# A change to a kernel

A Trainium2 kernel in raw Bass for eight cores. Each change is traced through the code before it is run; then its result is given, and at the end why.

## The inputs

From the reference program:

~~~python
D_MODEL = 1024
BATCH = 4
SEQ = 8192
DEPTH = 1
MLA_HEADS = 8
MLA_Q_LORA = 256
MLA_KV_LORA = 128
MLA_NOPE = 64
MLA_ROPE = 32
MLA_V = 64
SWA_HEADS = 8
SWA_KV_HEADS = 2
SWA_HEAD_DIM = 64
WINDOW = 128
BLOCK = 128
REL_BUCKETS = 32
REL_MAX_DIST = 128
ROPE_THETA = 10000.0
EPS = 1e-6
MLA_WIDTH = MLA_HEADS * MLA_V
SWA_WIDTH = SWA_HEADS * SWA_HEAD_DIM
MIX_WIDTH = MLA_WIDTH + SWA_WIDTH
IN_SPLITS = (MLA_Q_LORA, MLA_KV_LORA, MLA_ROPE,
             SWA_HEADS * SWA_HEAD_DIM, SWA_KV_HEADS * SWA_HEAD_DIM, SWA_KV_HEADS * SWA_HEAD_DIM,
             MIX_WIDTH)
IN_WIDTH = sum(IN_SPLITS)
def setup_inputs(seed: int = 0) -> dict:
    key = jax.random.key(seed)
    ks = jax.random.split(key, 16)
    f32 = jnp.float32
    x = jax.random.normal(ks[0], (BATCH, SEQ, D_MODEL), f32)
    offset = jax.random.randint(ks[1], (BATCH, 1), 0, 1024, dtype=jnp.int32)
    positions = (offset + jnp.arange(SEQ, dtype=jnp.int32)[None, :]).astype(jnp.int32)
    norm_gain = 1.0 + 0.05 * jax.random.normal(ks[2], (DEPTH, D_MODEL), f32)
    w_in = jax.random.normal(ks[3], (DEPTH, D_MODEL, IN_WIDTH), f32) * D_MODEL ** -0.5
    q_a_norm = 1.0 + 0.05 * jax.random.normal(ks[4], (DEPTH, MLA_Q_LORA), f32)
    w_q_b = jax.random.normal(ks[5], (DEPTH, MLA_Q_LORA, MLA_HEADS * (MLA_NOPE + MLA_ROPE)), f32) * MLA_Q_LORA ** -0.5
    kv_a_norm = 1.0 + 0.05 * jax.random.normal(ks[6], (DEPTH, MLA_KV_LORA), f32)
    w_kv_b = jax.random.normal(ks[7], (DEPTH, MLA_KV_LORA, MLA_HEADS * (MLA_NOPE + MLA_V)), f32) * MLA_KV_LORA ** -0.5
    sinks = jax.random.normal(ks[8], (DEPTH, SWA_HEADS), f32)
    rel_bias = 0.5 * jax.random.normal(ks[9], (REL_BUCKETS, SWA_HEADS), f32)
    w_out = jax.random.normal(ks[10], (DEPTH, MIX_WIDTH, D_MODEL), f32) * MIX_WIDTH ** -0.5
    final_norm = 1.0 + 0.05 * jax.random.normal(ks[11], (D_MODEL,), f32)
    return {"x": x, "positions": positions, "norm_gain": norm_gain, "w_in": w_in,
            "q_a_norm": q_a_norm, "w_q_b": w_q_b, "kv_a_norm": kv_a_norm, "w_kv_b": w_kv_b,
            "sinks": sinks, "rel_bias": rel_bias, "w_out": w_out, "final_norm": final_norm}
~~~

## The kernel

This version passes the check below. Parts that the changes do not touch are left out, as marked.

~~~python
import math
from contextlib import ExitStack
import numpy as np
import concourse.bass as bass
import concourse.mybir as mybir
from concourse.bass_utils import run_bass_kernel_spmd
F32 = mybir.dt.float32
BF16 = mybir.dt.bfloat16
I32 = mybir.dt.int32
AF = mybir.ActivationFunctionType
ALU = mybir.AluOpType
D_MODEL = 1024
# ... lines 13 to 17 left out
SBUF_END = 229376
# ... lines 19 to 25 left out
    def wait_ge(self, sem, v):
        if v > self.passed.get(sem.name, 0):
            self.passed[sem.name] = v
            self.e.wait_ge(sem, v)
def t5_thresholds():
    n = np.arange(0, 512)
    nf = np.maximum(n, 1).astype(np.float32)
    large = 16 + (np.log(nf / np.float32(16)) / np.float32(math.log(128 / 16)) * np.float32(16)).astype(np.int32)
    large = np.minimum(large, 31)
    b = np.where(n < 16, n, large)
    return [int(np.min(n[b >= k])) for k in range(1, 32)]
def step_plan(NSL):
    NT = 2 * NSL
    out = []
    seq = [0]
    def put(t, *entry):
        seq[0] += 1
        out.append((t, seq[0], entry))
    put(-60, "sq", 0, 0), put(-60, "sq", 0, 1), put(-60, "sq", 0, 2), put(-60, "sq", 0, 3)
    put(-40, "ss", 0), put(-39, "rs", 0)
    for kc in range(8):
# ... lines 47 to 49 left out
    base0 = 0.0
    for j in range(NSL + 1):
        a, o = 2 * j, 2 * j + 1
        groups = []
        if j < NSL:
            base = [("kv", a), ("kr", a), ("ks", a)]
# ... lines 56 to 58 left out
            for h in range(8):
# ... lines 60 to 62 left out
                if h in (3, 5, 7):
                    base += [("qs", j, h // 2)]
            costs = [{"kvss": 1, "qss": 2, "qh": 2}.get(b[0], 8) for b in base]
            tot, acc = sum(costs), 0
            for b, c in zip(base, costs):
                groups.append((acc / tot, b, c))
                acc += c
            if a + 2 < NT:
                groups.append((0.5, ("ss", a + 2), 8))
# ... lines 72 to 78 stand in the diff
            for n in range(8):
                f0 = 0.04 + 0.90 * n / 8
                groups.append((f0, ("sc", j - 1, n // 2, n % 2, 0), 1))
                groups.append((f0 + 0.02, ("sc", j - 1, n // 2, n % 2, 1), 1))
                groups.append((f0 + 0.13, ("pv", j - 1, n // 2, n % 2), 2))
        groups.sort(key=lambda g: g[0])
        L = sum(g[2] for g in groups)
        acc = base0
# ... lines 87 to 91 left out
        for b, t in done.items():
            if b[0] == "kvss":
                put(t + 8, "kvn", b[1])
            elif b[0] == "qss":
                put(t + 8, "qn", b[1])
            elif b[0] == "gate":
                put(t + 9, "sg", b[1], b[2])
            elif b[0] == "pv":
                put(t + 3, "yr", b[1], b[2], b[3])
                put(t + 10, "y", b[1], b[2], b[3])
            elif b[0] == "ss":
                put(t + 1, "rs", b[1])
# ... lines 104 to 111 stand in the diff
                put(base0 + (0.60 + 0.04 * k) * L, "sq", o + 2, k)
            t0 = max(base0 + 0.74 * L, done[("ss", a + 2)] + 9)
            for kc in range(8):
                put(t0 + 3 * kc, "h", a + 2, kc)
            t0 = max(t0 + 25, done[("ss", o + 2)] + 9)
            for kc in range(8):
                put(t0 + 3 * kc, "h", o + 2, kc)
        base0 = acc
# ... lines 120 to 127 left out
    for pos, en in enumerate(plan):
        if en[0] in GROUPS:
# ... lines 130 to 144 left out
def build(S):
    NSL = S // 1024
    NT = 2 * NSL
    TO = NSL * 512
    NB = max(1, NT // 4)
    SCALE = float((64 + 32) ** -0.5)
    nc = bass.Bass("TRN2", target_bir_lowering=False)
    def din(name, shape, dt=F32):
# ... lines 153 to 165 stand in the diff
    w3g_in = din("w3g", [128, 8 * 1024])
# ... lines 167 to 174 stand in the diff
    g_dram = nc.dram_tensor("g_spill", [NSL, 128, 8, 512], BF16, kind="Internal").ap()
    kr_dram = nc.dram_tensor("kr_spill", [32, S], BF16, kind="Internal").ap()
    tab_dram = nc.dram_tensor("tab_spill", [NT, 64, 512], F32, kind="Internal").ap()
    uid = [0]
    def SB(name, shape, dt, off):
        assert off % 32 == 0, (name, off)
        nb = int(np.prod(shape[1:])) * (2 if dt == BF16 else 4)
        assert SBUF_BASE <= off and off + nb <= SBUF_END, (name, off, nb)
        uid[0] += 1
        return nc.alloc_sbuf_tensor_at("%s_%d" % (name, uid[0]), list(shape), dt, offset=off)
    class Arena:
# ... lines 186 to 188 left out
        def get(self, name, shape, dt):
            nb = int(np.prod(shape[1:])) * (2 if dt == BF16 else 4)
            nb = (nb + 31) // 32 * 32
            t = SB(name, shape, dt, self.p)
            self.p += nb
            assert self.p <= self.end, (name, self.p, self.end)
            return t
    with ExitStack() as st:
        PSX = [st.enter_context(nc.psum_tensor("psx%d" % i, [128, 1024], F32)) for i in range(4)]
        def bank(i):
            return PSX[i // 2][:, (i % 2) * 512:(i % 2) * 512 + 512]
# ... lines 200 to 215 stand in the diff
        WKV = ca.get("wkv", [128, 1024], BF16)
        KVN = ca.get("kvn", [128, S], BF16)
        A0 = ca.p
        XT = [ca.get("xt%d" % i, [128, 8, 512], F32) for i in range(2)]
# ... lines 220 to 222 left out
        WA = ca.get("wa", [128, 8, 448], BF16)
        W2 = ca.get("w2", [128, 8, 256], BF16)
        WQ = ca.get("wq", [128, 2, 1024], BF16)
        B0 = ca.p
        W3Q = ca.get("w3q", [128, 8, 512], BF16)
        W3G = ca.get("w3g", [128, 8, 1024], BF16)
# ... lines 229 to 235 stand in the diff
        EB = ca.get("eb", [128, 2, 8, 128], F32)
        tmp_off = ca.p
# ... lines 238 to 240 left out
        GT = [ca.get("gt%d" % i, [128, 512], F32) for i in range(2)]
        YS = ca.get("ys", [128, 4, 128], BF16)
        RS = ca.get("rs", [128, 512], F32)
        TABO = ca.get("tabo", [128, 512], F32)
        TABX = ca.get("tabx", [128, 512], F32)
        T2 = ca.get("t2", [32, 512], F32)
        SQ2 = ca.get("sq2", [128, 2, 512], BF16)
        RS2 = ca.get("rs2", [128, 512], F32)
# ... lines 249 to 251 left out
        POSF = ta.get("posf", [128, 512], F32)
        ANG = ta.get("ang", [128, 512], F32)
        KI = ta.get("ki", [128, 512], I32)
        KF = ta.get("kf", [128, 512], F32)
        COS = ta.get("cos", [128, 512], F32)
        SIN = ta.get("sin", [128, 512], F32)
# ... lines 258 to 272 stand in the diff
        pa = Arena(A0, B0)
        KT = [pa.get("kt%d" % i, [128, S], BF16) for i in range(2)]
        VP = pa.get("vp", [128, S // 128, 3, 64], BF16)
        PT = [pa.get("pt%d" % i, [128, 2, 512], BF16) for i in range(3)]
        QR = [pa.get("qr%d" % i, [128, 2, 512], BF16) for i in range(4)]
        pb = Arena(B0, SBUF_END)
        YT = pb.get("yt", [128, 4, TO], BF16)
        WO = pb.get("wo", [128, 8, 1024], BF16)
# ... lines 281 to 285 left out
        JNK = pb.get("jnk", [128, 1024], BF16)
        RC = pb.get("rc", [128, 512], F32)
        s_cin = sem("const_loaded")
        s_const = sem("pool_const_made")
        s_wa = sem("wa_loaded")
        s_w2 = sem("w2_loaded")
        s_w3q = sem("w3q_loaded")
        s_w3g = sem("w3g_loaded")
# ... lines 294 to 300 stand in the diff
        s_tabo = sem("own_table_loaded")
        s_tabx = sem("other_table_loaded")
        s_esk = sem("exp_sinks_made")
        s_gqs = sem("query_gain_made")
# ... lines 305 to 310 stand in the diff
        s_rs = sem("rs_made")
        s_h = sem("h_piece_made")
# ... lines 313 to 317 left out
        s_vs1 = sem("vs_ones_set")
# ... lines 319 to 327 left out
        s_vp1 = sem("vp_ones_made")
        s_ql = [sem("q%d_loaded" % i) for i in range(4)]
        s_gl = [sem("g%d_loaded" % i) for i in range(2)]
        s_xo = [sem("xo%d_loaded" % i) for i in range(2)]
# ... lines 332 to 348 left out
        for en in plan:
# ... lines 350 to 357 left out
        for en in plan:
# ... lines 359 to 362 left out
        def bank_of(*en):
            return bank(where[en][0])
        def filled(*en):
            return gi[en] + 1
# ... lines 367 to 413 left out
        ff, of = {}, {}
# ... lines 415 to 426 left out
        def op_read(b, hf):
            return of[("op", b // 4, b % 4, hf)] + 1
# ... lines 429 to 446 stand in the diff
                    e.dma_start(out=tab_dram[4 * b + g, 0:32, :], in_=COS[32 * g:32 * g + 32, :]).then_inc(s_tabst[b], 16)
                    e.dma_start(out=tab_dram[4 * b + g, 32:64, :], in_=SIN[32 * g:32 * g + 32, :]).then_inc(s_tabst[b], 16)
# ... lines 449 to 462 left out
            for en in plan:
                k = en[0]
                if k == "h" and en[2] == 7 and en[1] + 2 < NT:
                    n = en[1] + 2
                    q.wait_ge(s_h, hidx[en] + 1)
                    e.dma_start(out=XT[n % 2][:].rearrange("p k t -> p (k t)"), in_=xt_in[n]).then_inc(s_x[n % 2], 16)
# ... lines 469 to 538 left out
        def pe_prog(e):
# ... lines 540 to 546 left out
            for en in plan:
# ... lines 548 to 601 left out
                elif k == "pv":
# ... lines 603 to 606 left out
                    q.wait_ge(s_vs1, 3 if j < 2 else 4)
                    for t in range(2):
# ... lines 609 to 618 stand in the diff
            def filler(en):
                if en[0] != "op":
                    b = bank(6 + ff[en] % 2) if en[1] < 3 else bank(7)
                    q.wait_ge(s_fr, ff[en] - (1 if en[1] < 3 else 0))
                if en[0] == "kn":
                    p, t = en[1], en[2]
                    q.wait_ge(s_wkv, 16)
                    e.matmul(b, lhsT=WKV[:, 128 * p:128 * p + 128], rhs=KVN[:, t * 512:(t + 1) * 512], start=True, stop=True).then_inc(s_ff, 1)
# ... lines 627 to 633 left out
                else:
# ... lines 635 to 638 left out
                    if j < NSL - 1:
                        q.wait_ge(s_rr, of[en[:4]])
                        q.wait_ge(s_fr, ff[("v", 2, NT - 1)] + 1)
# ... lines 642 to 667 left out
            for k in range(NS):
# ... lines 669 to 676 left out
                q.wait_ge(s_vp1, 2)
# ... lines 678 to 689 left out
        def act_prog(e):
            q = Eng(e)
            def sins(b):
# ... lines 693 to 712 stand in the diff
                    n = en[1]
                    q.wait_ge(s_fill, filled("ss", n))
                    if n >= 1:
                        q.wait_ge(s_h, 8 * n)
                    e.activation(out=RS[:], in_=bank_of("ss", n), func=AF.Ln, bias=EPSC[:, 0:1], scale=1.0 / D_MODEL).then_inc(free_sem("ss", n), 1)
                    q.wait_ge(free_sem("ss", n), freed("ss", n))
                    e.activation(out=RS[:], in_=RS[:], func=AF.Exp, scale=-0.5).then_inc(s_rs, 1)
                elif k == "rope":
                    sins(en[1])
                elif k in ("kv", "ql"):
                    i = en[2] if k == "ql" else 0
                    q.wait_ge(s_fill, filled(*en))
                    c = sq2cnt[en]
                    prev = [p_ for p_ in gi if p_[0] in ("kvss", "qss") and gi[p_] < gi[en]]
                    if prev:
                        q.wait_ge(s_fill, filled(*prev[-1]))
                    e.activation(out=SQ2[:, i, :], in_=bank_of(*en), func=AF.Square).then_inc(s_sq2, 1)
                elif k in ("kvss", "qss"):
                    r = rs2idx[en]
                    q.wait_ge(s_fill, filled(*en))
# ... lines 733 to 736 left out
                    e.activation(out=RS2[:], in_=bank_of(*en), func=AF.Ln, bias=EPSC[:, 0:1], scale=1.0 / (128 if k == "kvss" else 256)).then_inc(free_sem(*en), 1)
                    q.wait_ge(free_sem(*en), freed(*en))
                    e.activation(out=RS2[:], in_=RS2[:], func=AF.Exp, scale=-0.5).then_inc(s_rs2, 1)
# ... lines 740 to 745 left out
                elif k == "gate":
# ... lines 747 to 755 left out
                    T = GT[c % 2]
                    e.activation(out=T[:], in_=bank_of(*en), func=AF.Exp, scale=-1.0).then_inc(s_gact, 1)
                    q.wait_ge(s_gact, 3 * c + 1)
                    e.activation(out=T[:], in_=T[:], func=AF.Ln, bias=ONEC[:, 0:1]).then_inc(s_gact, 1)
                    q.wait_ge(s_gact, 3 * c + 2)
                    e.activation(out=T[:], in_=T[:], func=AF.Exp, scale=-1.0).then_inc(s_gact, 1)
                elif k == "sc":
                    j, i, g, t = en[1:]
                    c = 2 * (8 * j + 2 * i + g) + t
                    q.wait_ge(s_fill, filled(*en))
# ... lines 766 to 770 left out
                    e.activation(out=PX[c % 2][:], in_=bank_of(*en), func=AF.Exp).then_inc(free_sem(*en), 1)
                elif k == "yr":
# ... lines 773 to 775 left out
                    q.wait_ge(s_srow, c + 1)
                    e.activation(out=RCS[r, :], in_=RCS[r, :], func=AF.Ln).then_inc(s_srln, 1)
# ... lines 778 to 785 stand in the diff
            def out_norm(b):
                q.wait_ge(s_rr, op_read(b, 1))
                r = b % 2
                if b >= 2:
# ... lines 790 to 794 left out
                e.activation(out=SS4[:, r, 1:2], in_=SS4[:, r, 0:1], func=AF.Ln, bias=EPSC[:, 0:1], scale=1.0 / D_MODEL).then_inc(s_oss, 1)
                q.wait_ge(s_oss, 3 * b + 2)
                e.activation(out=SS4[:, r, 2:3], in_=SS4[:, r, 1:2], func=AF.Exp, scale=-0.5).then_inc(s_oss, 1)
            q.wait_ge(s_fill, max(filled("qh", NSL - 1, 7), filled("vs", NT - 1), filled("ql", NSL - 1, 1)))
            for k in range(NS):
# ... lines 800 to 805 left out
                e.activation(out=PT[k % 3][:, :, 0:w], in_=PSX[k % 2][:].rearrange("p (a b) -> p a b", a=2)[:, :, 0:w], func=AF.Exp).then_inc(s_exp, 1)
# ... lines 807 to 812 left out
        def dve_prog(e):
# ... lines 814 to 827 stand in the diff
                e.tensor_copy(out=KF[:], in_=KI[:]).then_inc(s_rope, 1)
                q.wait_ge(s_rope, n + 4)
                e.scalar_tensor_tensor(out=ANG[:], in0=KF[:], scalar=-C1, in1=ANG[:], op0=ALU.mult, op1=ALU.add).then_inc(s_rope, 1)
                q.wait_ge(s_rope, n + 5)
                e.scalar_tensor_tensor(out=ANG[:], in0=KF[:], scalar=-C2, in1=ANG[:], op0=ALU.mult, op1=ALU.add).then_inc(s_rope, 1)
                q.wait_ge(s_rope, n + 6)
                e.tensor_scalar(out=KF[:], in0=ANG[:], scalar1=math.pi, scalar2=-TWO_PI, op0=ALU.is_gt, op1=ALU.mult).then_inc(s_rope, 1)
                q.wait_ge(s_rope, n + 7)
                e.tensor_tensor(out=ANG[:], in0=ANG[:], in1=KF[:], op=ALU.add).then_inc(s_rope, 1)
                q.wait_ge(s_rope, n + 8)
                e.tensor_scalar(out=KF[:], in0=ANG[:], scalar1=-math.pi, scalar2=TWO_PI, op0=ALU.is_lt, op1=ALU.mult).then_inc(s_rope, 1)
                q.wait_ge(s_rope, n + 9)
                e.tensor_tensor(out=ANG[:], in0=ANG[:], in1=KF[:], op=ALU.add).then_inc(s_rope, 1)
                q.wait_ge(s_rope, n + 10)
                e.tensor_scalar(out=ANG[:], in0=ANG[:], scalar1=3.14159, scalar2=-3.14159, op0=ALU.min, op1=ALU.max).then_inc(s_rope, 1)
                q.wait_ge(s_rope, n + 11)
                e.tensor_scalar(out=KF[:], in0=ANG[:], scalar1=-1.0, scalar2=None, op0=ALU.mult).then_inc(s_rope, 1)
                q.wait_ge(s_rope, n + 12)
                e.tensor_tensor(out=KF[:], in0=KF[:], in1=ANG[:], op=ALU.max).then_inc(s_rope, 1)
            rope(0)
            e.memset(TABO[0:64, :], 1.0)
            for en in plan:
# ... lines 850 to 856 stand in the diff
                        if n >= 4:
                            q.wait_ge(s_fill, filled("gate", n // 2 - 2, 3))
                            q.wait_ge(s_fill, filled("qs", n // 2 - 2, 3))
                    else:
                        H = HX
                        if n >= 3:
                            q.wait_ge(s_fill, filled("vs", n - 2))
                            q.wait_ge(s_fill, filled("ks", n - 2))
# ... lines 865 to 870 stand in the diff
                    if n % 2 == 0:
                        T = TABO
                        q.wait_ge(s_tabo, 16 * (n // 2 + 1))
                    else:
                        T = TABX
# ... lines 876 to 879 left out
                    e.tensor_tensor(out=TABX[0:32, :], in0=b[64:96, :], in1=T[64:96, :], op=ALU.mult).then_inc(s_kr1, 1)
                    e.tensor_tensor(out=T2[:], in0=b[96:128, :], in1=T[96:128, :], op=ALU.mult).then_inc(free_sem(*en), 1)
# ... lines 882 to 885 left out
                elif k == "ks":
                    n = en[1]
                    j = n // 2
                    q.wait_ge(s_fill, filled(*en))
                    if j >= 2:
                        q.wait_ge(s_fill, filled("sc", j - 2, 3, 1, 1))
                    e.tensor_copy(out=KS[j % 2][:, (n % 2) * 512:(n % 2) * 512 + 512], in_=bank_of(*en)).then_inc(free_sem(*en), 1)
                elif k == "vs":
                    n = en[1]
                    j = n // 2
                    q.wait_ge(s_fill, filled(*en))
                    if j >= 2:
# ... lines 898 to 904 stand in the diff
                                  in_=bank_of(*en).rearrange("p (w g d) -> p w g d", w=4, g=2)).then_inc(free_sem(*en), 1)
# ... lines 906 to 912 stand in the diff
                    q.wait_ge(s_rs2, rs2idx[("qss", j)])
                    q.wait_ge(s_gqs, 1)
                    if j >= 1:
                        q.wait_ge(s_fill, filled("qh", j - 1, 7))
                    for i in range(2):
                        e.scalar_tensor_tensor(out=QN[:, i, :], in0=bank_of("ql", j, i), scalar=GQS[:, i:i + 1], in1=RS2[:],
                                               op0=ALU.mult, op1=ALU.mult).then_inc(free_sem("ql", j, i), 1)
                elif k == "qh":
                    j, h = en[1], en[2]
                    q.wait_ge(s_fill, filled(*en))
# ... lines 923 to 925 left out
                    e.tensor_tensor(out=QST[:, h, :], in0=bank_of(*en), in1=TABO[:], op=ALU.mult).then_inc(free_sem(*en), 1)
                elif k == "sg":
                    j, gt = en[1], en[2]
                    c = 8 * j + (gt + 4) % 8
                    q.wait_ge(s_gact, 3 * c + 3)
                    if j == 0:
                        q.wait_ge(s_fill, filled("eb", 7))
                    if j >= 2:
                        q.wait_ge(s_gd[j % 2], 16 * (j // 2))
                    ge = ("gate", j, gt)
                    e.tensor_tensor(out=SG[j % 2][:, gt, :], in0=bank_of(*ge), in1=GT[c % 2][:], op=ALU.mult).then_inc(free_sem(*ge), 1)
                elif k == "pv":
# ... lines 938 to 940 left out
                    q.wait_ge(s_fill, filled(*en))
                    q.wait_ge(s_esk, 1)
# ... lines 943 to 949 left out
                    e.tensor_tensor(out=RCS[r, :].rearrange("p (a b) -> p a b", a=4), in0=bank_of(*en)[r, :].rearrange("p (a b) -> p a b", a=4),
                                    in1=ESK[r, 4 * g:4 * g + 4].unsqueeze(2).to_broadcast([64, 4, 128]), op=ALU.add).then_inc(s_srow, 1)
                elif k == "y":
# ... lines 953 to 960 left out
                    e.tensor_tensor(out=YS[ro, :, :], in0=bank_of(*pe_)[ro, :].rearrange("p (a b) -> p a b", a=4),
                                    in1=RCS[r, :].rearrange("p (a b) -> p a b", a=4), op=ALU.mult).then_inc(free_sem(*pe_), 1)
# ... lines 963 to 1010 left out
            for k in range(NS):
# ... lines 1012 to 1023 left out
                if s == 4 * j + 3:
# ... lines 1025 to 1031 left out
                    e.tensor_tensor(out=YT[vr, p, j * 512:(j + 1) * 512], in0=acc[vr, :], in1=RC[sr, :], op=ALU.mult).then_inc(s_yn, 1)
# ... lines 1033 to 1040 left out
        def pool_prog(e):
# ... lines 1042 to 1046 left out
            e.memset(ONES[:], 1.0).then_inc(s_const, 1)
            e.memset(VS[0][:, :, 1, :], 1.0).then_inc(s_vs1, 1)
            e.memset(VS[1][:, :, 1, :], 1.0).then_inc(s_vs1, 1)
            e.dma_start(out=W2[:].rearrange("p k c -> p (k c)"), in_=w2_in).then_inc(s_w2, 16)
            e.dma_start(out=W3Q[:].rearrange("p k c -> p (k c)"), in_=w3q_in).then_inc(s_w3q, 16)
# ... lines 1052 to 1094 stand in the diff
                e.tensor_tensor(out=EB[:, t, :, :], in0=EB[:, t, :, :], in1=TM[t][:].unsqueeze(1).to_broadcast([128, 8, 128]), op=ALU.mult).then_inc(s_ebm, 1)
            q.wait_ge(s_ebm, 2)
            for b in range(NB):
                q.wait_ge(s_tabst[b], 128)
            for en in plan:
                if en[0] == "sc":
# ... lines 1101 to 1103 left out
                    if c >= 4:
                        pc = c // 2 - 2
                        q.wait_ge(s_fill, filled("pv", pc // 8, pc % 8 // 2, pc % 2))
                    e.tensor_tensor(out=PS[c % 4][:], in0=PX[c % 2][:], in1=EB[:, t, 4 * g:4 * g + 4, :].rearrange("p a b -> p (a b)"),
                                    op=ALU.mult).then_inc(s_pp, 1)
            q.wait_ge(s_qd, 16 * NSL)
# ... lines 1110 to 1116 stand in the diff
            for b in range(8):
                q.wait_ge(s_free[b], uses[b])
# ... lines 1119 to 1129 left out
def prep_inputs(inputs, B, S):
    NSL = S // 1024
    NT = S // 512
    x = np.asarray(inputs["x"], np.float32)
    pos = np.asarray(inputs["positions"], np.int32)
# ... lines 1135 to 1139 left out
    wa = kmajor(np.concatenate([w_in[:, 256:384], kr, kr[:, 16:32], kr[:, 0:16], w_in[:, 928:1056], w_in[:, 1056:1184]], axis=1))
    w2 = kmajor(w_in[:, 0:256])
# ... lines 1142 to 1145 left out
    w3q = kmajor(w_in[:, 416 + swa_order])
    w3g = kmajor(np.concatenate([w_in[:, 1184:1184 + 512], w_in[:, 1184 + 512 + swa_order]], axis=1))
    wqb = np.asarray(inputs["w_q_b"], np.float32)[0]
# ... lines 1149 to 1152 left out
    wq = kmajor(wqb[:, np.array(cols)])
    wkvb = np.asarray(inputs["w_kv_b"], np.float32)[0].reshape(128, 8, 128)
# ... lines 1155 to 1173 stand in the diff
        xb = np.zeros((S, D_MODEL), np.float32)
        pt = np.zeros((S,), np.int32)
        xo = np.zeros((NSL * 512, D_MODEL), np.float32)
        for j in range(NSL):
            for k, blk in enumerate(token_blocks(j, p)):
                r = j * 1024 + k * 128
                if blk >= 0:
                    xb[r:r + 128] = x[b, blk * 128:(blk + 1) * 128]
# ... lines 1182 to 1194 stand in the diff
    NSL = S // 1024
    out = np.zeros((B, S, D_MODEL), np.float32)
    for c in range(2 * B):
        b, p = c // 2, c % 2
        oc = np.asarray(results[c]["out"])
# ... lines 1200 to 1212 left out
~~~

## The check

Each version is built for the chip and then run in the instruction-level simulator with its race detector on. The run must end, and the outputs must be finite and agree with the reference within bounds. A version can fail by a data race, a semaphore race, a deadlock, NaN or inf, wrong values, a read of memory that it has not written, or a refusal by the build. The simulator fills memory that was never written with NaN and refuses most reads of bytes that still belong to an earlier tile.

## Change 1, to the kernel above

~~~diff
--- before.py
+++ after.py
@@ -72,7 +72,7 @@
                 groups.append((0.86, ("ss", o + 2), 8))
         if j == 0:
             for k in range(8):
-                groups.append((0.15 + 0.1 * k, ("eb", k), 6))
+                groups.append((0.80 + 0.02 * k, ("eb", k), 3))
         if j >= 1:
             for n in range(8):
                 groups.append((0.01 + 0.065 * n if n < 4 else (0.30 + (0.10 if j < NSL else 0.16) * (n - 4)), ("gate", j - 1, (n + 4) % 8), 8))
@@ -104,8 +104,9 @@
         if j == 0:
             for kc in range(8):
                 put(done[("ss", 1)] + 8 + kc, "h", 1, kc)
+            put(base0 + 50, "ind", 0), put(base0 + 55, "ind", 1)
             for b in range(1, max(1, NT // 4)):
-                put(base0 + 20 + 20 * b, "rope", b)
+                put(base0 + 10 + 30 * b, "rope", b)
         if j < NSL and a + 2 < NT:
             for k in range(4):
                 put(base0 + (0.28 + 0.04 * k) * L, "sq", a + 2, k)
@@ -153,13 +154,9 @@
         return nc.dram_tensor(name, list(shape), dt, kind="ExternalInput").ap()
     xt_in = din("xt", [NT, 128, 4096])
     x_own = din("x_own", [TO, D_MODEL])
-    pos_in = din("pos", [NT, 512], I32)
-    pos_bias = din("pos_bias", [1, 256], I32)
-    valid_in = din("valid", [128, 1])
-    consts_in = din("consts", [128, 8])
-    g1_in = din("g1", [128, 8])
-    gq_in = din("gq", [128, 2])
-    gk_in = din("gk", [128, 1])
+    pos_in = din("pos", [NB, 128, 512], I32)
+    cpack_in = din("cpack", [128, 48])
+    ipack_in = din("ipack", [128, 288], I32)
     wa_in = din("wa", [128, 8 * 448])
     w2_in = din("w2", [128, 8 * 256])
     w3q_in = din("w3q", [128, 8 * 512])
@@ -167,8 +164,6 @@
     wq_in = din("wq", [128, 2 * 1024])
     wkv_in = din("wkv", [128, 1024])
     wo_in = din("wo", [128, 8 * 1024])
-    sinks_in = din("sinks", [1, 8])
-    rbp_in = din("rbp", [33, 8])
     fg_in = din("fg", [1, D_MODEL])
     out_d = nc.dram_tensor("out", [TO, D_MODEL], F32, kind="ExternalOutput").ap()
     q_dram = nc.dram_tensor("q_spill", [NSL, 128, 8, 512], BF16, kind="Internal").ap()
@@ -200,16 +195,15 @@
         def sem(name):
             return st.enter_context(nc.semaphore(name))
         ca = Arena(SBUF_BASE, SBUF_END)
-        CONSTS = ca.get("consts", [128, 8], F32)
-        G1 = ca.get("g1", [128, 8], F32)
-        GQ = ca.get("gq", [128, 2], F32)
+        CPACK = ca.get("cpack", [128, 48], F32)
+        FREQ, SIGN, THR = CPACK[:, 0:1], CPACK[:, 1:2], CPACK[:, 2:3]
+        G1, GQ, GK, VALID = CPACK[:, 8:16], CPACK[:, 16:18], CPACK[:, 18:19], CPACK[:, 19:20]
+        SINKS, RBA, RBB = CPACK[:, 24:32], CPACK[:, 32:40], CPACK[:, 40:48]
         GQS = ca.get("gqs", [128, 2], F32)
-        GK = ca.get("gk", [128, 1], F32)
         EPSC = ca.get("eps", [128, 1], F32)
         PIH = ca.get("pih", [128, 1], F32)
         ONEC = ca.get("onec", [128, 1], F32)
         ESK = ca.get("esk", [128, 8], F32)
-        VALID = ca.get("valid", [128, 1], F32)
         SS4 = ca.get("ss4", [128, 2, 4], F32)
         ONES = ca.get("ones", [128, 128], BF16)
         TRI = ca.get("tri", [128, 128], BF16)
@@ -229,7 +223,7 @@
         HO = [ca.get("ho%d" % i, [128, 8, 512], BF16) for i in range(2)]
         sg_off = ca.p
         SG = [ca.get("sg%d" % i, [128, 8, 512], BF16) for i in range(2)]
-        IND = [SB("ind%d" % i, [96, 32, 128], BF16, sg_off + i * 8192) for i in range(2)]
+        IND = [SB("ind%d" % i, [128, 32, 128], BF16, sg_off + i * 8192) for i in range(2)]
         QS = [ca.get("qs%d" % i, [128, 4, 512], BF16) for i in range(2)]
         KS = [ca.get("ks%d" % i, [128, 1024], BF16) for i in range(2)]
         VS = [ca.get("vs%d" % i, [128, 8, 3, 64], BF16) for i in range(2)]
@@ -258,15 +252,11 @@
         POSI = SB("posi", [128, NB, 512], I32, sg_off - 8192)
         ea = Arena(ca.p, SBUF_END)
         pb_off = ea.p
-        PB = ea.get("pb", [96, 256], I32)
-        PBF = ea.get("pbf", [96, 256], F32)
-        PQT = ea.get("pqt", [96, 128], F32)
-        RBA = ea.get("rba", [96, 8], F32)
-        RBB = ea.get("rbb", [96, 8], F32)
-        RHI = ea.get("rhi", [96, 8], BF16)
-        RMI = ea.get("rmi", [96, 8], BF16)
-        RLO = ea.get("rlo", [96, 8], BF16)
-        D96 = ea.get("d96", [96, 8], BF16)
+        IPACK = ea.get("ipack", [128, 288], I32)
+        PBF = ea.get("pbf", [128, 288], F32)
+        PQT = ea.get("pqt", [128, 32], F32)
+        RBD = ea.get("rbd", [128, 8], F32)
+        DSP = ea.get("dsp", [128, 3, 8], BF16)
         TI = ea.get("ti", [128, 128], I32)
         TF = ea.get("tf", [128, 128], F32)
         TM = [SB("tm%d" % t, [128, 128], F32, pb_off + t * 512) for t in range(2)]
@@ -294,7 +284,8 @@
         s_wq = sem("wq_loaded")
         s_wkv = sem("wkv_loaded")
         s_wo = sem("wo_loaded")
-        s_posi = sem("positions_loaded")
+        s_posi = [sem("positions%d_loaded" % b) for b in range(NB)]
+        s_cpk = sem("const_pack_loaded")
         s_rope = sem("rope_angle_step")
         s_sin = sem("rope_sin_made")
         s_tabst = [sem("table%d_stored" % b) for b in range(NB)]
@@ -305,6 +296,7 @@
         s_ind = sem("bucket_indicator_made")
         s_ebm = sem("bias_factor_masked")
         s_x = [sem("xt%d_loaded" % i) for i in range(2)]
+        s_x0 = [sem("first_tile_part%d_loaded" % i) for i in range(4)]
         s_fill = sem("group_in_psum")
         s_free = [sem("bank%d_read" % b) for b in range(8)]
         s_sq = sem("x_squared")
@@ -429,18 +421,14 @@
         NOB = 4 * NSL
         def sync_prog(e):
             q = Eng(e)
-            for (t, src) in ((CONSTS, consts_in), (G1, g1_in), (GQ, gq_in), (GK, gk_in), (VALID, valid_in)):
-                e.dma_start(out=t[:], in_=src).then_inc(s_cin, 16)
-            for b in range(NB):
-                for g in range(4):
-                    e.dma_start(out=POSI[32 * g:32 * g + 32, b, :], in_=pos_in[4 * b + g:4 * b + g + 1, :].partition_broadcast(32)).then_inc(s_posi, 16)
-            e.dma_start(out=XT[0][:].rearrange("p k t -> p (k t)"), in_=xt_in[0]).then_inc(s_x[0], 16)
-            e.dma_start(out=ESK[:], in_=sinks_in.partition_broadcast(128)).then_inc(s_cin, 16)
-            e.dma_start(out=PB[:], in_=pos_bias.partition_broadcast(96)).then_inc(s_cin, 16)
-            for g in range(3):
-                e.dma_start(out=RBA[32 * g:32 * g + 32, :], in_=rbp_in[1:33, :]).then_inc(s_cin, 16)
-                e.dma_start(out=RBB[32 * g:32 * g + 32, :], in_=rbp_in[0:32, :]).then_inc(s_cin, 16)
+            e.dma_start(out=POSI[:, 0, :], in_=pos_in[0]).then_inc(s_posi[0], 16)
+            e.dma_start(out=CPACK[:], in_=cpack_in).then_inc(s_cpk, 16)
+            for i in range(4):
+                e.dma_start(out=XT[0][:, 2 * i:2 * i + 2, :].rearrange("p k t -> p (k t)"), in_=xt_in[0][:, 1024 * i:1024 * i + 1024]).then_inc(s_x0[i], 16)
+            e.dma_start(out=IPACK[:], in_=ipack_in).then_inc(s_cin, 16)
             e.dma_start(out=XT[1][:].rearrange("p k t -> p (k t)"), in_=xt_in[1]).then_inc(s_x[1], 16)
+            for b in range(1, NB):
+                e.dma_start(out=POSI[:, b, :], in_=pos_in[b]).then_inc(s_posi[b], 16)
             def store_tables(b):
                 q.wait_ge(s_sin, 2 * b + 2)
                 for g in range(4):
@@ -609,10 +597,13 @@
                         q.wait_ge(s_pp, c + t + 1)
                         m = e.matmul(bank_of(*en), lhsT=VS[j % 2][:, (1 - t) * 4 + i, g:g + 2, :], rhs=PS[(c + t) % 4][:], start=(t == 0), stop=(t == 1))
                 else:
-                    b = en[1]
-                    q.wait_ge(s_ind, b + 1)
+                    t, lo = en[1] // 4, 32 * (en[1] % 4)
+                    q.wait_ge(s_ind, t + 1)
+                    q.wait_ge(s_const, 9)
                     for i in range(32):
-                        m = e.matmul(bank_of(*en)[:, i * 8:(i + 1) * 8], lhsT=IND[b % 2][:, i, :], rhs=D96[:], start=True, stop=True)
+                        for part in range(3):
+                            m = e.matmul(bank_of(*en)[:, i * 8:i * 8 + 8], lhsT=IND[t][lo:lo + 32, i, :], rhs=DSP[lo:lo + 32, part, :],
+                                         start=(part == 0), stop=(part == 2))
                 m.then_inc(s_fill, 1)
             for b in range(8):
                 q.wait_ge(s_free[b], uses[b])
@@ -693,20 +684,22 @@
                 q.wait_ge(s_rope, 13 * b + 12)
                 if b >= 1:
                     q.wait_ge(s_tabst[b - 1], 128)
-                e.activation(out=SIN[:], in_=ANG[:], func=AF.Sin, scale=CONSTS[:, 1:2]).then_inc(s_sin, 1)
+                e.activation(out=SIN[:], in_=ANG[:], func=AF.Sin, scale=SIGN).then_inc(s_sin, 1)
                 q.wait_ge(s_rope, 13 * b + 13)
                 e.activation(out=COS[:], in_=KF[:], func=AF.Sin, scale=-1.0, bias=PIH[:, 0:1]).then_inc(s_sin, 1)
-            q.wait_ge(s_cin, 16 * 13)
+            q.wait_ge(s_cpk, 16)
             q.wait_ge(s_const, 1)
             sins(0)
-            e.activation(out=ESK[:], in_=ESK[:], func=AF.Exp).then_inc(s_esk, 1)
-            e.activation(out=GQS[:], in_=GQ[:], func=AF.Copy, scale=SCALE).then_inc(s_gqs, 1)
+            e.activation(out=ESK[:], in_=SINKS, func=AF.Exp).then_inc(s_esk, 1)
+            e.activation(out=GQS[:], in_=GQ, func=AF.Copy, scale=SCALE).then_inc(s_gqs, 1)
             for en in plan:
                 k = en[0]
                 if k == "sq":
                     n, i = en[1], en[2]
-                    q.wait_ge(s_x[n % 2], 16 * (n // 2 + 1))
-                    if n >= 1:
+                    if n == 0:
+                        q.wait_ge(s_x0[i], 16)
+                    else:
+                        q.wait_ge(s_x[n % 2], 16 * ((n + 1) // 2))
                         q.wait_ge(s_fill, filled("ss", n - 1))
                     e.activation(out=SQ[:, 2 * i:2 * i + 2, :], in_=XT[n % 2][:, 2 * i:2 * i + 2, :], func=AF.Square).then_inc(s_sq, 1)
                 elif k == "rs":
@@ -778,8 +771,7 @@
                     q.wait_ge(s_srln, c + 1)
                     e.activation(out=RCS[r, :], in_=RCS[r, :], func=AF.Exp, scale=-1.0).then_inc(s_srec, 1)
                 elif k == "eb":
-                    b = en[1]
-                    t, q0 = b // 4, (b % 4) * 32
+                    t, q0 = en[1] // 4, (en[1] % 4) * 32
                     q.wait_ge(s_fill, filled(*en))
                     e.activation(out=EB[:, t, :, q0:q0 + 32].rearrange("p h q -> p q h"), in_=bank_of(*en)[:, 0:256].rearrange("p (q h) -> p q h", h=8),
                                  func=AF.Exp).then_inc(free_sem(*en), 1)
@@ -814,14 +806,13 @@
             q = Eng(e)
             def rope(b):
                 n = 13 * b
-                if b == 0:
-                    q.wait_ge(s_posi, 64 * NB)
-                    q.wait_ge(s_cin, 16 * 13)
-                else:
+                q.wait_ge(s_posi[b], 16)
+                q.wait_ge(s_cpk, 16)
+                if b >= 1:
                     q.wait_ge(s_sin, 2 * b)
                 e.tensor_copy(out=POSF[:], in_=POSI[:, b, :]).then_inc(s_rope, 1)
                 q.wait_ge(s_rope, n + 1)
-                e.tensor_scalar(out=ANG[:], in0=POSF[:], scalar1=CONSTS[:, 0:1], scalar2=None, op0=ALU.mult).then_inc(s_rope, 1)
+                e.tensor_scalar(out=ANG[:], in0=POSF[:], scalar1=FREQ, scalar2=None, op0=ALU.mult).then_inc(s_rope, 1)
                 q.wait_ge(s_rope, n + 2)
                 e.tensor_scalar(out=KI[:], in0=ANG[:], scalar1=1.0 / TWO_PI, scalar2=None, op0=ALU.mult).then_inc(s_rope, 1)
                 q.wait_ge(s_rope, n + 3)
@@ -850,7 +841,10 @@
                 k = en[0]
                 if k == "h":
                     n, kc = en[1], en[2]
-                    q.wait_ge(s_x[n % 2], 16 * (n // 2 + 1))
+                    if n == 0:
+                        q.wait_ge(s_x0[kc // 2], 16)
+                    else:
+                        q.wait_ge(s_x[n % 2], 16 * ((n + 1) // 2))
                     q.wait_ge(s_rs, n + 1)
                     if n % 2 == 0:
                         H = HO[n // 2 % 2]
@@ -865,6 +859,11 @@
                     e.scalar_tensor_tensor(out=H[:, kc, :], in0=XT[n % 2][:, kc, :], scalar=G1[:, kc:kc + 1], in1=RS[:], op0=ALU.mult, op1=ALU.mult).then_inc(s_h, 1)
                 elif k == "rope":
                     rope(en[1])
+                elif k == "ind":
+                    t = en[1]
+                    q.wait_ge(s_const, 4)
+                    e.tensor_tensor(out=IND[t][:], in0=PQT[:].unsqueeze(2).to_broadcast([128, 32, 128]),
+                                    in1=PBF[:, 32 + t * 128:160 + t * 128].unsqueeze(1).to_broadcast([128, 32, 128]), op=ALU.is_ge).then_inc(s_ind, 1)
                 elif k == "kr":
                     n = en[1]
                     q.wait_ge(s_fill, filled(*en))
@@ -898,7 +897,7 @@
                         q.wait_ge(s_fill, filled("pv", j - 2, 3, 1))
                     q.wait_ge(s_vs1, 2)
                     if n == 1:
-                        e.tensor_scalar(out=VS[0][:, 4, 1, :], in0=ONES[:, 0:64], scalar1=VALID[:, 0:1], scalar2=None, op0=ALU.mult).then_inc(s_vs1, 1)
+                        e.tensor_scalar(out=VS[0][:, 4, 1, :], in0=ONES[:, 0:64], scalar1=VALID, scalar2=None, op0=ALU.mult).then_inc(s_vs1, 1)
                     if n == 5:
                         e.memset(VS[0][:, 4, 1, :], 1.0).then_inc(s_vs1, 1)
                     e.tensor_copy(out=VS[j % 2][:, (n % 2) * 4:(n % 2) * 4 + 4, 0::2, :],
@@ -906,7 +905,7 @@
                 elif k == "kvn":
                     n = en[1]
                     q.wait_ge(s_rs2, rs2idx[("kvss", n)])
-                    e.scalar_tensor_tensor(out=KVN[:, n * 512:(n + 1) * 512], in0=bank_of("kv", n), scalar=GK[:, 0:1], in1=RS2[:],
+                    e.scalar_tensor_tensor(out=KVN[:, n * 512:(n + 1) * 512], in0=bank_of("kv", n), scalar=GK, in1=RS2[:],
                                            op0=ALU.mult, op1=ALU.mult).then_inc(free_sem("kv", n), 1)
                 elif k == "qn":
                     j = en[1]
@@ -1052,43 +1051,30 @@
             e.dma_start(out=WQ[:].rearrange("p k c -> p (k c)"), in_=wq_in).then_inc(s_wq, 16)
             e.dma_start(out=W3G[:].rearrange("p k c -> p (k c)"), in_=w3g_in).then_inc(s_w3g, 16)
             e.dma_start(out=WKV[:], in_=wkv_in).then_inc(s_wkv, 16)
-            q.wait_ge(s_cin, 16 * 13)
-            e.tensor_copy(out=PBF[:], in_=PB[:]).then_inc(s_const, 1)
-            e.tensor_tensor(out=RBA[:], in0=RBA[:], in1=RBB[:], op=ALU.subtract).then_inc(s_const, 1)
+            q.wait_ge(s_cpk, 16)
+            q.wait_ge(s_cin, 16)
+            e.tensor_copy(out=PBF[:], in_=IPACK[:]).then_inc(s_const, 1)
+            e.tensor_tensor(out=RBD[:], in0=RBA, in1=RBB, op=ALU.subtract).then_inc(s_const, 1)
             q.wait_ge(s_const, 3)
-            e.tensor_scalar(out=PQT[:], in0=PBF[:, 128:256], scalar1=CONSTS[0:96, 2:3], scalar2=None, op0=ALU.subtract).then_inc(s_const, 1)
-            e.tensor_copy(out=RHI[:], in_=RBA[:]).then_inc(s_const, 1)
+            e.tensor_scalar(out=PQT[:], in0=PBF[:, 0:32], scalar1=THR, scalar2=None, op0=ALU.subtract).then_inc(s_const, 1)
+            e.tensor_copy(out=DSP[:, 0, :], in_=RBD[:]).then_inc(s_const, 1)
             q.wait_ge(s_const, 5)
-            e.tensor_tensor(out=RBA[:], in0=RBA[:], in1=RHI[:], op=ALU.subtract).then_inc(s_const, 1)
+            e.tensor_tensor(out=RBD[:], in0=RBD[:], in1=DSP[:, 0, :], op=ALU.subtract).then_inc(s_const, 1)
             q.wait_ge(s_const, 6)
-            e.tensor_copy(out=RMI[:], in_=RBA[:]).then_inc(s_const, 1)
+            e.tensor_copy(out=DSP[:, 1, :], in_=RBD[:]).then_inc(s_const, 1)
             q.wait_ge(s_const, 7)
-            e.tensor_tensor(out=RBA[:], in0=RBA[:], in1=RMI[:], op=ALU.subtract).then_inc(s_const, 1)
+            e.tensor_tensor(out=RBD[:], in0=RBD[:], in1=DSP[:, 1, :], op=ALU.subtract).then_inc(s_const, 1)
             q.wait_ge(s_const, 8)
-            e.tensor_copy(out=RLO[:], in_=RBA[:]).then_inc(s_const, 1)
-            q.wait_ge(s_const, 9)
-            e.tensor_copy(out=D96[0:32, :], in_=RHI[0:32, :]).then_inc(s_const, 1)
+            e.tensor_copy(out=DSP[:, 2, :], in_=RBD[:]).then_inc(s_const, 1)
+            e.iota(TI[:], pattern=[[1, 128]], base=0, channel_multiplier=-1).then_inc(s_const, 1)
             q.wait_ge(s_const, 10)
-            e.tensor_copy(out=D96[32:64, :], in_=RMI[32:64, :]).then_inc(s_const, 1)
+            e.tensor_copy(out=TF[:], in_=TI[:]).then_inc(s_const, 1)
             q.wait_ge(s_const, 11)
-            e.tensor_copy(out=D96[64:96, :], in_=RLO[64:96, :]).then_inc(s_const, 1)
-            q.wait_ge(s_const, 12)
-            for b in range(8):
-                t, q0 = b // 4, (b % 4) * 32
-                if b >= 2:
-                    q.wait_ge(s_fill, filled("eb", b - 2))
-                for i in range(32):
-                    m = e.tensor_scalar(out=IND[b % 2][:, i, :], in0=PBF[:, t * 128:(t + 1) * 128], scalar1=PQT[:, q0 + i:q0 + i + 1], scalar2=None,
-                                        op0=ALU.is_le)
-                m.then_inc(s_ind, 1)
-            e.iota(TI[:], pattern=[[1, 128]], base=0, channel_multiplier=-1).then_inc(s_const, 1)
-            q.wait_ge(s_const, 13)
-            e.tensor_copy(out=TF[:], in_=TI[:]).then_inc(s_const, 1)
-            q.wait_ge(s_const, 14)
             e.tensor_scalar(out=TRI[:], in0=TF[:], scalar1=0.0, scalar2=None, op0=ALU.is_ge).then_inc(s_const, 1)
             e.tensor_scalar(out=TM[0][:], in0=TF[:], scalar1=0.0, scalar2=None, op0=ALU.is_lt).then_inc(s_const, 1)
             e.tensor_scalar(out=TM[1][:], in0=TF[:], scalar1=0.0, scalar2=None, op0=ALU.is_ge).then_inc(s_const, 1)
-            q.wait_ge(s_const, 17)
+            q.wait_ge(s_const, 14)
+            q.wait_ge(s_ind, 2)
             for t in range(2):
                 for b in range(4 * t, 4 * t + 4):
                     q.wait_ge(free_sem("eb", b), freed("eb", b))
@@ -1110,7 +1096,7 @@
             q.wait_ge(s_fill, max(filled("vs", NT - 1), filled("ks", NT - 1), filled("ss", NT - 1)))
             e.memset(VP[:, :, 1, :], 1.0).then_inc(s_vp1, 1)
             q.wait_ge(s_vp1, 1)
-            e.tensor_scalar(out=VP[:, 4, 1, :], in0=ONES[:, 0:64], scalar1=VALID[:, 0:1], scalar2=None, op0=ALU.mult).then_inc(s_vp1, 1)
+            e.tensor_scalar(out=VP[:, 4, 1, :], in0=ONES[:, 0:64], scalar1=VALID, scalar2=None, op0=ALU.mult).then_inc(s_vp1, 1)
             q.wait_ge(s_fill, NG)
             for i in range(2):
                 q.wait_ge(s_gd[i], 16 * (NSL // 2))
@@ -1155,19 +1141,20 @@
     wkv = np.ascontiguousarray(np.concatenate([wkvb[:, :, 0:64].reshape(128, 512), wkvb[:, :, 64:128].reshape(128, 512)], axis=1))
     wo = np.asarray(inputs["w_out"], np.float32)[0]
     wo = kmajor(np.concatenate([wo[0:512], wo[512 + swa_order]], axis=0))
-    g1 = np.ascontiguousarray(np.asarray(inputs["norm_gain"], np.float32)[0].reshape(8, 128).T)
-    gq = np.ascontiguousarray(np.asarray(inputs["q_a_norm"], np.float32)[0].reshape(2, 128).T)
-    gk = np.ascontiguousarray(np.asarray(inputs["kv_a_norm"], np.float32)[0].reshape(128, 1))
-    sinks = np.ascontiguousarray(np.asarray(inputs["sinks"], np.float32)[0].reshape(1, 8))
     rb = np.asarray(inputs["rel_bias"], np.float32)
-    rbp = np.ascontiguousarray(np.concatenate([np.zeros((1, 8), np.float32), rb], axis=0))
+    rbp = np.concatenate([np.zeros((1, 8), np.float32), rb], axis=0)
     fg = np.ascontiguousarray(np.asarray(inputs["final_norm"], np.float32).reshape(1, D_MODEL))
-    consts = np.zeros((128, 8), np.float32)
+    consts = np.zeros((128, 48), np.float32)
     pidx = np.arange(128)
     consts[:, 0] = (10000.0 ** (-((pidx % 16).astype(np.float64)) / 16.0)).astype(np.float32)
     consts[:, 1] = np.where((pidx % 32) < 16, -1.0, 1.0)
-    thr = np.array([-2.0e9] + t5_thresholds(), np.float32)
-    consts[0:96, 2] = np.tile(thr, 3)
+    consts[:, 2] = np.tile(np.array([-2.0e9] + t5_thresholds(), np.float32), 4)
+    consts[:, 8:16] = np.asarray(inputs["norm_gain"], np.float32)[0].reshape(8, 128).T
+    consts[:, 16:18] = np.asarray(inputs["q_a_norm"], np.float32)[0].reshape(2, 128).T
+    consts[:, 18] = np.asarray(inputs["kv_a_norm"], np.float32)[0]
+    consts[:, 24:32] = np.asarray(inputs["sinks"], np.float32)[0][None, :]
+    consts[:, 32:40] = np.tile(rbp[1:33], (4, 1))
+    consts[:, 40:48] = np.tile(rbp[0:32], (4, 1))
     in_maps = []
     for c in range(2 * B):
         b, p = c // 2, c % 2
@@ -1182,13 +1169,16 @@
                     pt[r:r + 128] = pos[b, blk * 128:(blk + 1) * 128]
             xo[j * 512:(j + 1) * 512] = xb[j * 1024:j * 1024 + 512]
         xt = np.ascontiguousarray(xb.reshape(NT, 512, 8, 128).transpose(0, 3, 2, 1).reshape(NT, 128, 4096))
-        valid = np.ones((128, 1), np.float32) * (1.0 if p == 1 else 0.0)
+        cpack = consts.copy()
+        cpack[:, 19] = 1.0 if p == 1 else 0.0
         w0 = (2 + p - 1) * 128
+        ipack = np.zeros((128, 288), np.int32)
+        ipack[:, 0:32] = np.repeat(pos[b, w0 + 128:w0 + 256].reshape(4, 32), 32, axis=0)
+        ipack[:, 32:288] = pos[b, w0:w0 + 256][None, :]
+        pos_rows = np.repeat(pt.reshape(NT // 4, 4, 512), 32, axis=1)
         in_maps.append({
-            "xt": xt, "x_own": xo, "pos": np.ascontiguousarray(pt.reshape(NT, 512)),
-            "pos_bias": np.ascontiguousarray(pos[b:b + 1, w0:w0 + 256]), "valid": valid, "consts": consts,
-            "g1": g1, "gq": gq, "gk": gk, "wa": wa, "w2": w2, "w3q": w3q, "w3g": w3g, "wq": wq, "wkv": wkv, "wo": wo,
-            "sinks": sinks, "rbp": rbp, "fg": fg,
+            "xt": xt, "x_own": xo, "pos": np.ascontiguousarray(pos_rows), "cpack": cpack, "ipack": ipack,
+            "wa": wa, "w2": w2, "w3q": w3q, "w3g": w3g, "wq": wq, "wkv": wkv, "wo": wo, "fg": fg,
         })
     return in_maps
 def assemble(results, B, S):
~~~

### Trace

1. Hunks in order.
- Plan: `eb` moves to 0.80+0.02k at cost 3; new `ind` entries at 50 and 55; `rope` b moves to 10+30b.
- Inputs: seven small inputs and the bias positions become `cpack` [128,48] and `ipack` [128,288]; `pos` becomes [NB,128,512].
- SBUF: `CPACK` views replace five tiles; `IND` grows to 128 partitions; `IPACK`, `PBF`, `PQT`, `RBD`, `DSP` replace the old scratch.
- Semaphores: `s_posi[b]`, `s_cpk`, `s_x0[i]`.
- Sync: packed loads, with tile 0 in four parts.
- PE: `eb` becomes 32 × 3 matmuls with K=32.
- ACT, DVE: new waits and views; `ind` runs on DVE.
- Pool: the constant chain is renumbered and `IND` work is removed.
- Host: packing of the new arrays.

2. Tile 0. Part i loads `XT[0][:, 2 * i:2 * i + 2, :]` from columns 1024i to 1024i+1023, which is two rows of 512. `sq` (0,i) reads the same two rows behind `s_x0[i]`. `h` (0,kc) waits `s_x0[kc // 2]`: kc=0 part 0, kc=5 part 2, kc=7 part 3. All four parts are covered by their readers.

3. Does the later `s_x` count still fit? `s_x[0]` now receives its first 16 from tile 2. The formula 16*((n+1)//2) gives 16 for n=2, 32 for n=4, and for odd tiles 16 at n=1 and 32 at n=3. For n=14 it gives 112, the seventh load of the even slot. The reload of tile 2 waits on `h` (0,7), and DVE had waited for every part by then, so overwriting is ordered.

4. Positions. `np.repeat(pt.reshape(NT // 4, 4, 512), 32, axis=1)` puts tile 4b+g on partitions 32g to 32g+31, as the four broadcasts did. `POSI` is 4*2048 = 8192 bytes at `sg_off - 8192`, which is exactly `HO[1]`. Can `h` (2,·) overwrite `POSI` before `rope` 3 has read it? At full length `rope` 3 sits at 10+90 = 100. `h` (2,0) starts no earlier than 0.74L. Visible j=0 costs include `ss` 16, `eb` 24, `qh` 16, `qs` at least 24, and kv/kr/ks 24 for the even tile alone. The remaining projections are in left-out lines, but their `kv`, `kr`, `ks`, `vs`, `ql` groups for the slab add at least 56 more. L is therefore about 160 or above, and 0.74L is near 118. Both accesses are also on DVE, and `rope` waits on its own copy through `s_rope`.

5. Constant views. Columns 0..2, 8..15, 16..17, 18, 19, 24..31, 32..39 and 40..47 match the host writes one for one. DVE waits `s_cpk` in `rope(0)` before any use of `FREQ`, `G1`, `GK` or `VALID`. ACT waits it before `sins(0)`, `SINKS` and `GQ`; Pool waits it before `RBA` and `THR`. The removed `16 * 13` waits thus have a replacement on all three engines.

6. Pool numbering. `ONES` gives 1; `PBF` 2, `RBD` 3; wait 3; `PQT` 4, `DSP` part 0 5; wait 5; subtract 6; wait 6; part 1 7; wait 7; subtract 8; wait 8; part 2 9; iota 10; wait 10; `TF` 11; wait 11; three masks reach 14; wait 14. The totals agree. Each read of `RBD` or a `DSP` part follows a wait on its writer.

7. Could PE's `q.wait_ge(s_const, 9)` be met by the iota while part 2 is unfinished? The Trainium skill's GPSIMD page says each core starts N+1 only after finishing its share of N, and that an instruction completes only when all eight cores have. The iota cannot complete before part 2. By the same reasoning `q.wait_ge(s_const, 4)` on DVE implies `PQT`, and through the explicit wait 3 also `PBF`. Apart from ACT's wait for 1, any other `s_const` wait is in lines not printed.

8. `TM` aliasing. `TM` covers `pb_off` to +1024, inside `IPACK` (1152 bytes), not `PBF`. `IPACK`'s only reader is the Pool copy that gives `s_const` 2, and the masks come after wait 3. Scratch sums to 1152+1152+128+32+64+512+512 = 3552 against 3776 before; `CPACK` adds 32 bytes over the five removed tiles. Space shrinks.

9. `ind` on DVE. Both inputs are fp32 in SBUF from partition 0: `PQT` [128,32,step 0] and `PBF` [128,step 0,128]; output bf16 [128,32,128]. PQT ≥ PBF is the old PBF ≤ PQT. Column offsets 32 and 160 select the previous and own key blocks. On partitions 32g.., `ipack[:, 0:32]` holds queries 32g to 32g+31, so `IND[t][lo:lo+32, i, :]` is query 32g+i, matching `q0 = (en[1] % 4) * 32` in ACT. Values agree for eb 0, eb 5 (t=1, lo=32) and eb 7 (t=1, lo=96).

10. `IND` shares bytes with `SG`. The first `sg` with j=0 waits `filled("eb", 7)`, after all indicator reads by PE. The two `ind` writes precede it on DVE, and PE waits `s_ind` t+1 for them. Pool waits `s_ind` 2 before moving on, so later reuse of the scratch is behind DVE's reads.

11. The `eb` matmuls. For each i, part 0 starts, parts 1 and 2 accumulate on the same 8 columns, then the next i starts. The start clears bits for the whole bank but keeps data, and no other i is still open. High, middle and low bf16 parts sum to the fp32 difference, as 96 rows did. Is a start at partition 96 legal? The Trainium skill's tensor page lists row tile positions 0/32/64/96, and both operands start at the same `lo`. Different row tiles of one tiling mode may not write one bank and quadrant at once, but one `eb` uses a single row tile; bank reuse comes after ACT has freed it.

12. Ordering cycles. DVE `ind` needs Pool up to 4, which needs only two loads. Pool then needs `ind` and the `eb` evacuations; PE `eb` needs `ind` and Pool 9; ACT `eb` needs PE. `rope` 1..3 need their own position loads and the sines and table stores of earlier ropes. No printed line closes a ring. `sc` in slab 1 comes after `eb` at up to 0.94L in slab 0.

13. Weighing. No fault follows from the printed lines. The riskiest new access is the K=32 matmul at partition 96 reading `IND` and `DSP`; `q.wait_ge(s_ind, t + 1)` and `q.wait_ge(s_const, 9)` close its order, and 96 is a listed row position. The residual risk is a builder refusal of that operand start, or an unseen `s_const` wait above 14. The forecast is that it passes.

Verdict before the run: it passes the check (chance of passing: 70 in 100).

### Result

The version passed the check. It also gave the right result on a Trainium2 chip.

## Why change 1 passed

A near version failed with a data race:

~~~text
PsumBankConflict: PSUM bank conflict (core 0): PE WRITE(psx1) and the earlier PE WRITE(psx1) both use PSUM bank 2, partitions 0-31, and nothing orders them: the earlier instruction is PE instruction #276 and engine PE is only synchronized with PE instructions through #132. PSUM collision: two Tensor Engine matmuls from different row tiles (stationary operands at SBUF partitions 0 and 32, tiling mode 32x128) write the same PSUM bank quadrant (partitions 0-127 and 0-127) without ordering. The PE array runs different row tiles of one tiling mode concurrently; on trn2 this is NRT error 1004 (PSUM_COLLISION) at 4 or more fp32 columns per matmul and silently wrong sums at 1-2 columns.
[cut]
~~~

From that version to this one (the hunks that bear on the fault; 3 others are left out):

~~~diff
--- before.py
+++ after.py
@@ -72,6 +72,6 @@
                 groups.append((0.86, ("ss", o + 2), 8))
         if j == 0:
-            for k in range(4):
-                groups.append((0.80 + 0.05 * k, ("eb", k), 4))
+            for k in range(8):
+                groups.append((0.80 + 0.02 * k, ("eb", k), 3))
         if j >= 1:
             for n in range(8):
@@ -598,13 +598,11 @@
                         m = e.matmul(bank_of(*en), lhsT=VS[j % 2][:, (1 - t) * 4 + i, g:g + 2, :], rhs=PS[(c + t) % 4][:], start=(t == 0), stop=(t == 1))
                 else:
-                    t = en[1] // 2
+                    t, lo = en[1] // 4, 32 * (en[1] % 4)
                     q.wait_ge(s_ind, t + 1)
                     q.wait_ge(s_const, 9)
-                    for r in range(2):
-                        lo = 32 * (2 * (en[1] % 2) + r)
-                        for i in range(32):
-                            for part in range(3):
-                                m = e.matmul(bank_of(*en)[:, (32 * r + i) * 8:(32 * r + i) * 8 + 8], lhsT=IND[t][lo:lo + 32, i, :], rhs=DSP[lo:lo + 32, part, :],
-                                             start=(part == 0), stop=(part == 2))
+                    for i in range(32):
+                        for part in range(3):
+                            m = e.matmul(bank_of(*en)[:, i * 8:i * 8 + 8], lhsT=IND[t][lo:lo + 32, i, :], rhs=DSP[lo:lo + 32, part, :],
+                                         start=(part == 0), stop=(part == 2))
                 m.then_inc(s_fill, 1)
             for b in range(8):
~~~

The new PE code could most easily have broken in where each K=32 matmul sits in the array. `lo = 32 * (en[1] % 4)` fixes one row tile for a whole `eb` group, so the 32 × 3 = 96 matmuls into `bank_of(*en)` all start at the same SBUF partition. Each column group of 8 is opened by `start=(part == 0)` and closed before the next one opens.

The near version had four groups. Its `for r in range(2)` with `lo = 32 * (2 * (en[1] % 2) + r)` sent two row tiles, 0 and 32 or 64 and 96, to one bank with nothing between them. The message names partitions 0 and 32, mode 32x128 and bank 2. The pair is likely an r=0 and an r=1 matmul of one `eb` with even index.

The deciding rule is in the Trainium skill's PSUM page and in the message: different row tiles of one tiling mode may not write the same bank and quadrant at once. PE program order is not enough.

With eight groups, a change of row tile falls only between groups. A later group that takes the same bank must follow ACT's read, counted by `free_sem(*en)`; PE's wait for that count is in left-out lines. Eight columns per matmul is in the message's error 1004 range, but no chip run of the near version is shown.

The trace in hindsight. The forecast was right. Step 11 decided it: it names the row-tile rule and that one `eb` uses a single row tile. Recounted: scratch 3552 against 3776 bytes, `s_const` reaching 14, the `s_x` value 112 for tile 14, and 0.94L for the last `eb`. Step 4's length of about 160 rests partly on left-out projection groups: 88 is printed, `qh` at 16 has its cost printed but its append in left-out lines, and 56 is assumed. Step 11's bank release rests on a left-out PE wait. The pass settles step 13's doubts about the operand start at partition 96 and about an unseen `s_const` wait above 14; the chip result agrees.

To carry over. When a contraction is cut to 32 rows at different start partitions, list the row tiles of one tiling mode that write each PSUM bank and quadrant between two releases of it; more than one needs a wait or an explicit drain between them, because PE program order does not separate row tiles of one tiling mode.
